# A change to a kernel

A Trainium2 kernel in raw Bass. Each change is traced through the code before it is run; then its result is given, and at the end why.

## The inputs

From the reference program:

~~~python
D_MODEL = 1024
BATCH = 1
SEQ = 1024
DEPTH = 2
DEC_BATCH = 8
DEC_SEQ = 8
PAST_LEN = 1024
PAGE_SIZE = 128
HEAD_DIM = 64
N_EVEN = (DEPTH + 1) // 2
N_ODD = DEPTH // 2
NSA_HEADS = 8
NSA_KV = 2
NSA_REP = NSA_HEADS // NSA_KV
CMP_STRIDE = 16
CMP_BLOCK = 2 * CMP_STRIDE
CMP_HIDDEN = 2 * HEAD_DIM
SEL_BLOCK = 64
N_SELECT = 16
WINDOW = 512
Q_BLOCK = 128
ROPE_DIM = HEAD_DIM // 4
ROPE_THETA = 500000.0
RWKV_HEADS = 8
RWKV_WIDTH = RWKV_HEADS * HEAD_DIM
LORA_W = 64
LORA_A = 64
LORA_G = 128
RWKV_GN_EPS = 64e-5
GLA_HEADS = 4
GLA_DK = D_MODEL // 2 // GLA_HEADS
GLA_DV = D_MODEL // GLA_HEADS
GLA_RANK = 16
GLA_TAU = 16.0
GLA_CHUNK = 64
D_FF = ((8 * D_MODEL // 3 + 255) // 256) * 256
NSA_Q = NSA_HEADS * HEAD_DIM
NSA_KVW = 3 * 2 * NSA_KV * HEAD_DIM
NSA_IN = NSA_Q + NSA_KVW + 3 * NSA_HEADS
RWKV_IN = 3 * RWKV_WIDTH + LORA_W + LORA_A + LORA_G
EVEN_IN = NSA_IN + RWKV_IN
MIX_WIDTH = NSA_Q + RWKV_WIDTH
GLA_KW = GLA_HEADS * GLA_DK
GLA_VW = GLA_HEADS * GLA_DV
~~~

The reference program's inputs, by name, type and shape:

~~~text
x_prompt: float32 [1, 1024, 1024]
x_sample: float32 [8, 8, 1024]
cache_nsa_kv: float32 [1, 80, 128, 4, 2, 64]
cache_nsa_win: float32 [1, 8, 512, 2, 2, 64]
state_rwkv: float32 [1, 8, 8, 64, 64]
state_rwkv_shift: float32 [1, 8, 1792]
state_gla: float32 [1, 8, 4, 128, 256]
page_table: int32 [8, 8]
norm_mix: float32 [2, 1024]
norm_ffn: float32 [2, 1024]
w_in_even: float32 [1, 1024, 3096]
nsa_qnorm: float32 [1, 64]
nsa_knorm: float32 [1, 3, 64]
cmp_w1: float32 [1, 2, 32, 64, 128]
cmp_w2: float32 [1, 2, 128, 64]
cmp_pe: float32 [1, 2, 32, 64]
rwkv_mu: float32 [1, 1792]
rwkv_w0: float32 [1, 512]
rwkv_wB: float32 [1, 64, 512]
rwkv_a0: float32 [1, 512]
rwkv_aB: float32 [1, 64, 512]
rwkv_gB: float32 [1, 128, 512]
rwkv_kk: float32 [1, 512]
rwkv_ka: float32 [1, 512]
rwkv_rk: float32 [1, 8, 64]
rwkv_ln_w: float32 [1, 512]
rwkv_ln_b: float32 [1, 512]
w_out_even: float32 [1, 1024, 1024]
w_in_odd: float32 [1, 1024, 3088]
gla_gate_up: float32 [1, 16, 512]
gla_gate_b: float32 [1, 512]
gla_norm: float32 [1, 256]
w_out_odd: float32 [1, 1024, 1024]
ffn_gate: float32 [2, 1024, 2816]
ffn_up: float32 [2, 1024, 2816]
ffn_down: float32 [2, 2816, 1024]
~~~

## The kernel

This version passes the check below. Parts that the changes do not touch are left out, as marked.

~~~python
from contextlib import ExitStack
import numpy as np
import concourse.bass as bass
from concourse import mybir
F32 = mybir.dt.float32
F32R = mybir.dt.float32r
I32 = mybir.dt.int32
ALU = mybir.AluOpType
ACT = mybir.ActivationFunctionType
AX = mybir.AxisListType.X
ds = bass.ds
P = 128
D = 1024
KT = D // P
NP = 1024
NB, SS = 8, 8
NS = NB * SS
TOK = NP + NS
HD = 64
FF = 2816
FT = FF // P
PARTS = ((0, 5), (5, 5), (10, 4), (14, 4), (18, 4))
CH = ((0, 384), (384, 384), (768, 320))
NCMP = 63
# ... lines 25 to 29 left out
RT = 14
# ... lines 31 to 60 left out
    half = 8
# ... lines 62 to 73 left out
        self.sem = ctx.enter_context(nc.semaphore(name))
        self.waited = {}
    def mark(self, instruction):
        instruction.then_inc(self.sem, 1)
    def next(self, engine, n=1):
        who = str(engine.engine)
        self.waited[who] = self.waited.get(who, 0) + n
        engine.wait_ge(self.sem, self.waited[who])
# ... lines 82 to 84 left out
    sb = lambda name, shape: ctx.enter_context(nc.sbuf_tensor(name, shape, F32))
    sem = lambda n: ctx.enter_context(nc.semaphore(n))
    param = sb("param", [P, sum(n for _, n in PARAMS)])
    col, at = {}, 0
# ... lines 89 to 99 left out
    g.ps = ctx.enter_context(nc.psum_tensor("ps", [P, 8, 512], F32))
    return g
def allocate_mixer(g, ctx, shapes):
    sb = lambda name, shape: ctx.enter_context(g.nc.sbuf_tensor(name, shape, F32))
    layer = g.layer
    const = sb(f"const{layer}", [P, sum(int(np.prod(s[1:])) for s in shapes.values())])
    items, at = {}, 0
# ... lines 107 to 118 left out
        def _(sp):
            for c, (o, n) in enumerate(CH):
                sp.dma_start(g.resid[:, :, o:o + n], d.x[:, :, o:o + n]).then_inc(g.tokens_moved, 16)
            sp.dma_start(g.param[:, :], d.param).then_inc(g.tokens_moved, 16)
            sp.wait_ge(g.tokens_moved, 64)
        @block.gpsimd
        def _(pool):
            pool.memset(g.mean[:, :], 1.0 / D)
def rmsnorm(g, name, gain, out, const=None):
# ... lines 128 to 130 left out
    with ExitStack() as ctx:
        sq = ctx.enter_context(nc.sbuf_tensor(name + "sq", [P, 2, KT, 384], F32))
        rs = ctx.enter_context(nc.sbuf_tensor(name + "rs", [P, 3, 384], F32))
        normed = ctx.enter_context(nc.sbuf_tensor(name + "normed", [P, KT if pair else 1, 384], F32))
        block = ctx.enter_context(nc.Block())
        if const is not None:
            @block.sync
            def _(sp):
                sp.dma_start(g.const[:, :], const).then_inc(g.const_here, 16)
                sp.wait_ge(g.const_here, 16 * (g.layer + 1))
# ... lines 141 to 156 left out
        def _(pe):
            for c, (o, n) in enumerate(CH):
                s.squared.next(pe)
                for k in range(KT):
                    mm = pe.matmul(g.ps[:, c, 0:n], g.mean[:, :], sq[:, c % 2, k, 0:n], start=(k == 0), stop=(k == KT - 1))
                s.mean_ready.mark(mm)
# ... lines 163 to 189 left out
        sb = lambda n, shape, dt=F32: ctx.enter_context(nc.sbuf_tensor(name + n, shape, dt))
        NF = PARTS[0][1]
        wg, wu = sb("wg", [P, KT, P]), sb("wu", [P, KT, P])
# ... lines 193 to 197 left out
        silu, prod = sb("silu", [P, TOK]), sb("prod", [P, TOK])
        hh, hl = sb("hh", [P, NF, TOK], F32R), sb("hl", [P, NF, TOK], F32R)
        flat = lambda x: x.rearrange("p a n -> p (a n)")
        block = ctx.enter_context(nc.Block())
        @block.sync
        def _(sp):
            sp.dma_start(wg[:, :, :], w_gate[0]).then_inc(s.gate_here, 16)
            sp.dma_start(wu[:, :, :], w_up[0]).then_inc(s.up_here, 16)
            with sp.Fori(1, FT) as i:
                sp.wait_ge(s.gate_lo, i + F0)
                sp.dma_start(wg[:, :, :], w_gate[ds(i, 1)].rearrange("a p k n -> (a p) k n")).then_inc(s.gate_here, 16)
                sp.wait_ge(s.up_lo, i + F0)
                sp.dma_start(wu[:, :, :], w_up[ds(i, 1)].rearrange("a p k n -> (a p) k n")).then_inc(s.up_here, 16)
# ... lines 211 to 337 left out
    here = (s.here0, s.here1)
# ... lines 339 to 343 left out
        block = ctx.enter_context(nc.Block())
        @block.sync
        def _(sp):
            sp.dma_start(act_in[:, first:KT, :], waiting).then_inc(g.acts_here, 16)
            for t in range(2):
                sp.dma_start(wo[t][:, :, :], w[t]).then_inc(here[t], 16)
            with sp.Fori(1, KT // 2) as i:
                for t in range(2):
                    sp.wait_ge(s.lo, 2 * i + (T0 + t - 1))
                    sp.dma_start(wo[t][:, :, :], w[ds(2 * i + t, 1)].rearrange("a p k n -> (a p) k n")).then_inc(here[t], 16)
        @block.gpsimd
        def _(pool):
            with pool.Fori(0, KT // 2) as i:
                for t in range(2):
                    pool.wait_ge(s.hi, 2 * i + T0 + t + 1)
                    pool.tensor_tensor(ol[t][:, :, :], wo[t][:, :, :], oh[t][:, :, :].bitcast(F32), ALU.subtract).then_inc(s.lo, 1)
# ... lines 360 to 398 left out
def nsa_project(g, d):
# ... lines 400 to 402 left out
    with ExitStack() as ctx:
        sem = lambda s: ctx.enter_context(nc.semaphore("np_" + s))
        sb = lambda s, shape: ctx.enter_context(nc.sbuf_tensor("np_" + s, shape, F32))
# ... lines 406 to 412 left out
        product, squared, summed, root, scaled = sem("product"), sem("squared"), sem("summed"), sem("root"), sem("scaled")
        freed_a, freed_v = sem("freed_a"), sem("freed_v")
        normed, turned, moved, stored = sem("normed"), sem("turned"), sem("moved"), [sem("stored0"), sem("stored1")]
        block = ctx.enter_context(nc.Block())
# ... lines 417 to 481 left out
        def _(dve):
# ... lines 483 to 486 left out
            for t, R in tiles:
# ... lines 488 to 514 left out
                dve.tensor_tensor(v[:, :, 8:16], rot[0:R, 2], rot[0:R, 3], ALU.add).then_inc(normed, 1)
# ... lines 516 to 519 left out
def nsa_compress(g, d):
    nc = g.nc
# ... lines 522 to 541 stand in the diff
            for i in range(4):
                src = d.kv[i * 256:(i + 1) * 256, :].rearrange("(p e) c -> p e c", e=2)
                for s in range(4):
                    at = 384 * (s // 2) + 64 * (s % 2)
                    sp.dma_start(rows[:, i, s, :].rearrange("p (e c) -> p e c", e=2), src[:, :, at:at + 64]).then_inc(rows_here, 16)
            sp.dma_start(w1[:, :, :, :], d.cmp_w1).then_inc(w_here, 16)
# ... lines 548 to 561 stand in the diff
            for s in range(2):
# ... lines 563 to 566 left out
            for s in range(4):
                for i in range(4):
                    mm = pe.transpose(g.ps[:, s, i * P:(i + 1) * P], rows[:, i, s, :], g.ident)
# ... lines 570 to 595 stand in the diff
            hidden(0)
            for s in range(4):
                if s + 1 < 4:
                    hidden(s + 1)
                if s >= 1:
                    pe.wait_ge(c_out, s)
                compressed(s)
        @block.scalar
        def _(act):
            act.wait_ge(biased, 1)
            act.activation(bias[:, :], g.ps[:, 4, 0:2], ACT.Copy).then_inc(bias_ready, 1)
            act.wait_ge(bias_ready, 1)
            for s in range(4):
                act.wait_ge(h_done, s + 1)
# ... lines 610 to 632 stand in the diff
    def keys(t, part):
# ... lines 634 to 644 left out
    past = [sum(1 for s in steps if s[0] < i) for i in range(len(items) + 1)]
    with ExitStack() as ctx:
        sem = lambda s: ctx.enter_context(nc.semaphore("na_" + s))
        sb = lambda s, shape: ctx.enter_context(nc.sbuf_tensor("na_" + s, shape, F32))
# ... lines 649 to 656 left out
        block = ctx.enter_context(nc.Block())
# ... lines 658 to 819 left out
def nsa_sample(g, d):
    nc = g.nc
    with ExitStack() as ctx:
        sem = lambda s: ctx.enter_context(nc.semaphore("ns_" + s))
        sb = lambda s, shape: ctx.enter_context(nc.sbuf_tensor("ns_" + s, shape, F32))
        past = [sb("past0", [P, 8, 2 * P]), sb("past1", [P, 8, 2 * P])]
        win = [sb("win0", [P, 4, 2 * P]), sb("win1", [P, 4, 2 * P])]
        newv = sb("newv", [SS, NB, 2 * P])
        gate = sb("gate", [P, 4, 3])
        qs = sb("qs", [P, NB, 32])
# ... lines 830 to 838 left out
        pt = ctx.enter_context(nc.sbuf_tensor("ns_pages", [1, NB * 8], I32))
        pt_here, small_here, gates_out, queries = sem("pt_here"), sem("small_here"), sem("gates_out"), sem("queries")
        past_here = [sem("past_here0"), sem("past_here1")]
        scored, maxed, cmp_exp, cmp_norm, cmp_turned, cmp_moved = (sem(s) for s in
            ("scored", "maxed", "cmp_exp", "cmp_norm", "cmp_turned", "cmp_moved"))
        imp_row, imp_moved, imp_sum, dropped, expd = (sem(s) for s in ("imp_row", "imp_moved", "imp_sum", "dropped", "expd"))
        turned, moved, summed, mixed, o_turned, o_out = (sem(s) for s in ("turned", "moved", "summed", "mixed", "o_turned", "o_out"))
        block = ctx.enter_context(nc.Block())
# ... lines 847 to 861 stand in the diff
                    sp.wait_ge(summed, b // 2)
                for i in range(8):
# ... lines 864 to 869 stand in the diff
                for j in range(4):
                    b, gr = 2 * i + j // 2, j % 2
                    yield j, b, gr, qs[64 * gr:64 * gr + 64, b, :]
            pe.wait_ge(queries, 1)
            for i in range(4):
                for j, b, gr, q in combos(i):
                    if gr == 0:
                        pe.wait_ge(past_here[b % 2], 9 * 16 * (i + 1))
# ... lines 878 to 899 left out
                for a in range(14):
# ... lines 901 to 905 left out
                    if a == 11:
# ... lines 907 to 912 stand in the diff
                    fv = slice(P + 64 * gr, P + 64 * gr + 64)
# ... lines 914 to 1013 left out
    sb = lambda name, shape: ctx.enter_context(g.nc.sbuf_tensor(name, shape, F32))
# ... lines 1015 to 1017 left out
    g.gates = sb("gates", [P, 9, 24])
    g.kcT = sb("kcT", [P, 9, NCMP])
    g.vc = sb("vc", [P, 9, 2, HD])
RWKV_GROUPS = [(0, 4), (4, 4), (8, 4), (12, 4), (16, 1)]
def rwkv_mix(g, d):
# ... lines 1023 to 1028 stand in the diff
            lw=sb("lw", [P, 2, 512]),
            shift=sb("shift", [P, RT, NB]), last=sb("last", [P, RT, 9]),
            raw=sb("raw", [P, TOK]),
            r=sb("r", [P, TOK]), k=sb("k", [P, TOK]), v=sb("v", [P, TOK]),
            ar=sb("ar", [P, 17, 2, 64]),
            bt=sb("bt", [P, TOK]), kt=sb("kt", [P, TOK]), cum=sb("cum", [P, TOK]),
# ... lines 1035 to 1044 stand in the diff
        s = signals(nc, ctx, "rw_", "product raw_ready mixed_in za_ready kk_squared kk_summed kk_root "
# ... lines 1046 to 1048 left out
        small, st_here, stored = (ctx.enter_context(nc.semaphore("rw_" + n)) for n in ("small", "st_here", "stored"))
# ... lines 1050 to 1060 left out
            def _(sp):
                sp.dma_start(d.last, b.last[:, :, :]).then_inc(small, 16)
                sp.wait_ge(small, 48)
# ... lines 1064 to 1069 left out
        def _(sp):
            if i == 0:
                sp.dma_start(b.lw[:, :, :].rearrange("p a n -> p (a n)"), d.lora).then_inc(small, 16)
                sp.dma_start(b.shift[:, :, :], d.shift).then_inc(small, 16)
                sp.dma_start(b.w[0][:, :, :], d.w_rwkv[0]).then_inc(w_here[0], 16)
            if i + 1 < RT:
                sp.dma_start(b.w[(i + 1) % 2][:, :, :], d.w_rwkv[i + 1]).then_inc(w_here[(i + 1) % 2], 16)
        @block.tensor
        def _(pe):
            pe.wait_ge(w_here[i % 2], 16 * (i // 2 + 1))
            for k in range(KT):
                for c, (o, n) in enumerate(CH):
                    mm = pe.matmul(g.ps[:, c, 0:n], b.w[i % 2][:, k, :], g.act[:, k, o:o + n], start=(k == 0), stop=(k == KT - 1))
            s.product.mark(mm)
# ... lines 1084 to 1113 left out
def rwkv_prepare(g, d, b, s, j, st_here):
# ... lines 1115 to 1117 left out
    ps3 = lambda first: [(g.ps[:, first + c, 0:n], o, n) for c, (o, n) in enumerate(CH)]
    with nc.Block() as block:
        @block.sync
        def _(sp):
            sp.dma_start(b.st8[:, :, :], d.srwkv[j]).then_inc(st_here, 16)
# ... lines 1123 to 1156 left out
        def _(dve):
# ... lines 1158 to 1194 left out
            dve.tensor_copy(b.endp[:, 16:24].unsqueeze(2), b.e[:, NP:TOK].rearrange("p (b q) -> p b q", q=SS)[:, :, 7:8])
# ... lines 1196 to 1206 stand in the diff
                        at, art = b.ar[h, c0 + c, 0, :], b.ar[h, c0 + c, :, :].rearrange("p a t -> p (a t)")
                        tri = g.ps[h, c // 2, 256 * (c % 2):256 * (c % 2) + 256]
# ... lines 1209 to 1211 left out
                        for x, src in enumerate((at, b.bt[h, t], b.kt[h, t], b.v[h, t])):
# ... lines 1213 to 1329 stand in the diff
            sp.dma_start(d.rw_p[j], b.st[:, :]).then_inc(stored, 16)
            sp.dma_start(d.rw_s[j], b.st8[:, :, :]).then_inc(stored, 16)
            sp.wait_ge(stored, 48 * j + 32)
def rwkv_finish(g, d, b, s, j, stored):
    nc = g.nc
    col = lambda name: g.col[name][:, j:j + 1]
    ps3 = lambda first: [(g.ps[:, first + c, 0:n], o, n) for c, (o, n) in enumerate(CH)]
    with nc.Block() as block:
# ... lines 1338 to 1349 left out
        def _(act):
            s.var_ready.next(act)
            for p, o, n in ps3(0):
                a = act.activation(b.cum[:, o:o + n], p, ACT.Sqrt, bias=g.col["gneps"], scale=1.0 / HD)
            s.var_root.mark(a)
# ... lines 1355 to 1374 left out
        def _(sp):
            s.gated.next(sp)
            sp.dma_start(d.rwkv_out[:, j, :], b.y[:, :]).then_inc(stored, 16)
            sp.wait_ge(stored, 48 * (j + 1))
def gla_mix(g, d):
    nc = g.nc
    with ExitStack() as ctx:
        sb = lambda s, shape: ctx.enter_context(nc.sbuf_tensor("gl_" + s, shape, F32))
        b = names(
            wq=sb("wq", [P, KT, P]), wk=sb("wk", [P, KT, P]), wv=sb("wv", [P, KT, 256]), wgd=sb("wgd", [P, KT, 16]),
            up=sb("up", [16, 512]), gd=sb("gd", [16, TOK]),
            q=sb("q", [P, TOK]), k=sb("k", [P, TOK]), v=sb("v", [P, 9, 256]), cum=sb("cum", [P, TOK]), e=sb("e", [P, TOK]),
# ... lines 1387 to 1395 stand in the diff
            def _(sp):
                sp.dma_start(b.wgd[:, :, :], d.w_gla_gd).then_inc(here, 16)
                sp.dma_start(b.up[:, :], d.gate_up).then_inc(here, 16)
            @block.tensor
            def _(pe):
                pe.wait_ge(here, 32)
                for k in range(KT):
                    for c, (o, n) in enumerate(CH):
                        mm = pe.matmul(g.ps[0:16, c, 0:n], b.wgd[:, k, :], g.act[:, k, o:o + n], start=(k == 0), stop=(k == KT - 1))
                s.gd_ready.mark(mm)
            @block.scalar
            def _(act):
                s.gd_ready.next(act)
                for c, (o, n) in enumerate(CH):
                    act.activation(b.gd[:, o:o + n], g.ps[0:16, c, 0:n], ACT.Copy)
# ... lines 1411 to 1417 stand in the diff
    with nc.Block() as block:
        @block.sync
        def _(sp):
            sp.dma_start(b.wk[:, :, :], d.w_gla_qk[4 + h]).then_inc(here, 16)
# ... lines 1422 to 1427 stand in the diff
            for p, o, n in ps3(0):
                mm = pe.matmul(p, b.up[:, h * P:h * P + P], b.gd[:, o:o + n], start=True, stop=True)
            s.logit.mark(mm)
            pe.wait_ge(here, 32 + 64 * h + 32)
# ... lines 1432 to 1439 left out
            for t in range(9):
# ... lines 1441 to 1443 left out
                for k in range(KT):
# ... lines 1445 to 1450 stand in the diff
            act.activation(b.e[:, :], b.cum[:, :], ACT.Abs)
# ... lines 1452 to 1464 left out
            for i in range(4):
# ... lines 1466 to 1471 stand in the diff
            for p, o, n in ps3(0):
# ... lines 1473 to 1506 left out
def gla_chunks(g, d, b, s, h, stored):
    nc = g.nc
    with nc.Block() as block:
# ... lines 1510 to 1597 left out
        def _(sp):
            s.state.next(sp, 17)
# ... lines 1600 to 1616 stand in the diff
            sp.wait_ge(stored, 64 * (h + 1))
        @block.tensor
        def _(pe):
            s.squared.next(pe)
            for x in range(2):
# ... lines 1622 to 1635 stand in the diff
            s.squared.mark(act.activation(sq[1][:, :], b.o[:, 1, :], ACT.Square))
            s.mean_ready.next(act)
# ... lines 1638 to 1648 stand in the diff
            dve.reciprocal(b.e[:, :], b.e[:, :])
            dve.drain()
            for x in range(2):
# ... lines 1652 to 1659 stand in the diff
    with ExitStack() as ctx:
# ... lines 1661 to 1688 left out
        def _(sp):
            sp.dma_start(d.y, g.resid[:, :, :]).then_inc(g.tokens_moved, 16)
            sp.dma_start(d.win_rows, d.cache_win_rows[:, 8:512, :]).then_inc(g.tokens_moved, 16)
            sp.wait_ge(g.tokens_moved, 64 + 32)
# ... lines 1693 to 1705 left out
    kv = w[:, 512:1280].reshape(D, 3, 2, P)
# ... lines 1707 to 1757 left out
    kv = np.concatenate([k, v], axis=2)
    rows, win = kv[:, 0:2].reshape(TOK, 4, 2, HD), kv[:, 2]
    win_s = np.concatenate([o["win_rows"].reshape(NB, 504, 2, 2, HD), win[NP:].reshape(NB, SS, 2, 2, HD)], axis=1)
    last = o["last"].transpose(2, 1, 0).reshape(9, RT * P)
    order = np.concatenate([np.arange(1536, 1792)] + [np.arange(P) + 512 * s + P * j for j in range(4) for s in range(3)])
    last = last[:, np.argsort(order)]
# ... lines 1764 to 1769 left out
~~~

## The check

Each version is built for the chip and then run in the instruction-level simulator with its race detector on. The run must end, and the outputs must be finite and agree with the reference within bounds. A version can fail by a data race, a semaphore race, a deadlock, NaN or inf, wrong values, a read of memory that it has not written, or a refusal by the build. The simulator fills memory that was never written with NaN and refuses most reads of bytes that still belong to an earlier tile.

## Change 1, to the kernel above

~~~diff
--- before.py
+++ after.py
@@ -522,20 +522,31 @@
     with ExitStack() as ctx:
         sem = lambda s: ctx.enter_context(nc.semaphore("nc_" + s))
         sb = lambda s, shape: ctx.enter_context(nc.sbuf_tensor("nc_" + s, shape, F32))
-        past = [sb("past0", [P, NB, 512]), sb("past1", [P, NB, 512])]
+        past = [sb(f"past{i}", [P, NB, 512]) for i in range(2)]
         rows = sb("rows", [P, 4, 4, P])
         pairs = sb("pairs", [P, 4, 512])
         w1 = sb("w1", [P, 2, 16, P])
         w2 = sb("w2", [P, 2, HD])
         pe_in = sb("pe", [P, 2, 16])
         bias = sb("bias", [P, 2])
-        hid = sb("hid", [P, 2, 9, NCMP])
+        hid = sb("hid", [P, 2, NB + 2, NCMP])
         pt = ctx.enter_context(nc.sbuf_tensor("nc_pages", [1, NB * 8], I32))
         w_here, rows_here, pt_here = sem("w_here"), sem("rows_here"), sem("pt_here")
-        past_here = [sem("past_here0"), sem("past_here1")]
+        past_here = [[sem(f"past_here{of}{i}") for i in range(2)] for of in range(2)]
         turned, moved, biased, bias_ready = sem("turned"), sem("moved"), sem("biased"), sem("bias_ready")
         h_done, h_out, c_done, c_out = sem("h_done"), sem("h_out"), sem("c_done"), sem("c_out")
         block = ctx.enter_context(nc.Block())
+        def pages(eng, of):
+            for s in range(4):
+                if s >= 2:
+                    eng.wait_ge(h_done, s - 1)
+                for b in (2 * of, 2 * of + 1):
+                    for i in range(8):
+                        at = (4 * (s % 2) + b) * 8 + i
+                        page = eng.value_load(pt[0:1, at:at + 1], min_val=0, max_val=79)
+                        eng.dma_start(past[s % 2][:, 2 * b:2 * b + 2, i * 64:(i + 1) * 64],
+                                      d.cache_cmp[ds(page, 1), :, 2 * (s // 2):2 * (s // 2) + 2, :].rearrange("a p g n -> (a p) g n"))\
+                           .then_inc(past_here[of][s % 2], 16)
         @block.sync
         def _(sp):
             sp.dma_start(pt[:, :], d.pages).then_inc(pt_here, 16)
@@ -548,14 +559,11 @@
             sp.dma_start(w2[:, :, :], d.cmp_w2).then_inc(w_here, 16)
             sp.dma_start(pe_in[:, :, :], d.cmp_pe).then_inc(w_here, 16)
             sp.wait_ge(pt_here, 16)
-            for s in range(4):
-                if s >= 2:
-                    sp.wait_ge(h_done, s - 1)
-                for b in range(NB):
-                    for i in range(8):
-                        page = sp.value_load(pt[0:1, b * 8 + i:b * 8 + i + 1], min_val=0, max_val=79)
-                        sp.dma_start(past[s % 2][:, b, i * 64:(i + 1) * 64],
-                                     d.cache_cmp[ds(page, 1), :, s, :].rearrange("a p n -> (a p) n")).then_inc(past_here[s % 2], 16)
+            pages(sp, 0)
+        @block.gpsimd
+        def _(pool):
+            pool.wait_ge(pt_here, 16)
+            pages(pool, 1)
         @block.tensor
         def _(pe):
             pe.wait_ge(w_here, 48)
@@ -570,26 +578,32 @@
                 mm.then_inc(turned, 1)
             pe.wait_ge(moved, 4)
             def hidden(s):
-                pe.wait_ge(past_here[s % 2], 64 * 16 * (s // 2 + 1))
+                for of in range(2):
+                    pe.wait_ge(past_here[of][s % 2], 16 * 16 * (s // 2 + 1))
                 if s >= 2:
                     pe.wait_ge(h_out, s - 1)
                 b = 2 * (s % 2)
                 for l in range(16):
                     w = w1[:, s // 2, l, :]
-                    pe.matmul(g.ps[:, b, 0:504].rearrange("p (a n) -> p a n", n=NCMP), w, past[s % 2][:, :, l:l + 497:8],
-                              start=(l == 0), stop=(l == 15))
-                    mm = pe.matmul(g.ps[:, b + 1, 0:NCMP], w, pairs[:, s, l:l + 497:8], start=(l == 0), stop=(l == 15))
+                    mm = pe.matmul(g.ps[:, b, 0:504].rearrange("p (a n) -> p a n", n=NCMP), w, past[s % 2][:, :, l:l + 497:8],
+                                   start=(l == 0), stop=(l == 15))
+                    if s % 2 == 0:
+                        mm = pe.matmul(g.ps[:, b + 1, 0:2 * NCMP].rearrange("p (a n) -> p a n", n=NCMP), w, pairs[:, s:s + 2, l:l + 497:8],
+                                       start=(l == 0), stop=(l == 15))
                 mm.then_inc(h_done, 1)
             def compressed(s):
                 pe.wait_ge(h_out, s + 1)
-                q = 64 * (s % 2)
+                prompt = s % 2 == 0
+                if s == 0:
+                    pe.wait_ge(bias_ready, 1)
                 if s < 2:
-                    if s == 0:
-                        pe.wait_ge(bias_ready, 1)
-                    pe.matmul(g.ps[q:q + 64, 6, 0:504], w2[:, 0, :], hid[:, s % 2, 0:8, :].rearrange("p a n -> p (a n)"), start=True, stop=True)
-                    mm = pe.matmul(g.ps[q:q + 64, 7, 0:NCMP], w2[:, 0, :], hid[:, s % 2, 8, :], start=True, stop=True)
+                    for gr in range(2):
+                        q = slice(64 * gr, 64 * gr + 64)
+                        mm = pe.matmul(g.ps[q, 6, 0:252].rearrange("p (a n) -> p a n", n=NCMP), w2[:, 0, :], hid[:, s % 2, gr:8:2, :], start=True, stop=True)
+                        if prompt:
+                            mm = pe.matmul(g.ps[q, 7, 0:NCMP], w2[:, 0, :], hid[:, s % 2, 8 + gr, :], start=True, stop=True)
                 else:
-                    for b in range(9):
+                    for b in range(10 if prompt else 8):
                         mm = pe.matmul(g.ps[0:NCMP, 4 + b // 8, 64 * (b % 8):64 * (b % 8) + 64], hid[:, s % 2, b, :], w2[:, 1, :],
                                        start=True, stop=True)
                 mm.then_inc(c_done, 1)
@@ -610,23 +624,28 @@
                 if s >= 2:
                     act.wait_ge(c_done, s - 1)
                 b = 2 * (s % 2)
-                act.activation(hid[:, s % 2, 0:8, :].rearrange("p a n -> p (a n)"), g.ps[:, b, 0:504], ACT.Gelu_apprx_tanh, bias=bias[:, s // 2:s // 2 + 1])
-                act.activation(hid[:, s % 2, 8, :], g.ps[:, b + 1, 0:NCMP], ACT.Gelu_apprx_tanh, bias=bias[:, s // 2:s // 2 + 1])\
-                   .then_inc(h_out, 1)
+                h = hid[:, s % 2, :, :].rearrange("p a n -> p (a n)")
+                a = act.activation(h[:, 0:504], g.ps[:, b, 0:504], ACT.Gelu_apprx_tanh, bias=bias[:, s // 2:s // 2 + 1])
+                if s % 2 == 0:
+                    a = act.activation(h[:, 504:630], g.ps[:, b + 1, 0:126], ACT.Gelu_apprx_tanh, bias=bias[:, s // 2:s // 2 + 1])
+                a.then_inc(h_out, 1)
         @block.vector
         def _(dve):
             for s in range(4):
                 dve.wait_ge(turned, s + 1)
                 dve.tensor_copy(pairs[:, s, :], g.ps[:, s, :]).then_inc(moved, 1)
             for s in range(4):
-                q = 64 * (s % 2)
                 dve.wait_ge(c_done, s + 1)
+                half = slice(4 * (s % 2), 4 * (s % 2) + 4)
                 if s < 2:
-                    dve.tensor_copy(g.kcT[q:q + 64, 0:8, :], g.ps[q:q + 64, 6, 0:504].rearrange("p (a n) -> p a n", n=NCMP))
-                    dve.tensor_copy(g.kcT[q:q + 64, 8, :], g.ps[q:q + 64, 7, 0:NCMP]).then_inc(c_out, 1)
+                    m = dve.tensor_copy(g.kcT[:, half, :], g.ps[:, 6, 0:252].rearrange("p (a n) -> p a n", n=NCMP))
+                    if s == 0:
+                        m = dve.tensor_copy(g.kcT[:, 8, :], g.ps[:, 7, 0:NCMP])
                 else:
-                    dve.tensor_copy(g.vc[0:NCMP, 0:8, s % 2, :], g.ps[0:NCMP, 4, :].rearrange("p (a n) -> p a n", n=HD))
-                    dve.tensor_copy(g.vc[0:NCMP, 8, s % 2, :], g.ps[0:NCMP, 5, 0:HD]).then_inc(c_out, 1)
+                    m = dve.tensor_copy(g.vc[0:NCMP, half, :, :], g.ps[0:NCMP, 4, :].rearrange("p (a x n) -> p a x n", x=2, n=HD))
+                    if s == 2:
+                        m = dve.tensor_copy(g.vc[0:NCMP, 8, :, :], g.ps[0:NCMP, 5, 0:P].rearrange("p (x n) -> p x n", n=HD))
+                m.then_inc(c_out, 1)
 def nsa_prompt(g, d):
     nc = g.nc
     items = [(t, h, part) for t in range(8) for h in range(8) for part in range(2)]
@@ -847,15 +866,6 @@
         @block.sync
         def _(sp):
             sp.dma_start(pt[:, :], d.pages).then_inc(pt_here, 16)
-            sp.dma_start(newv[:, :, 0:2 * P], d.kv[NP:TOK, 512:768].rearrange("(b q) c -> q b c", q=SS)).then_inc(small_here, 16)
-            sp.dma_start(d.gate_rows, g.gates[0:NS, 8, :]).then_inc(gates_out, 16)
-            sp.wait_ge(gates_out, 16)
-            for i in range(4):
-                for b2 in range(2):
-                    for h in range(8):
-                        r0 = 64 * b2 + 8 * h
-                        sp.dma_start(gate[r0:r0 + 8, i, :], d.gate_rows[(2 * i + b2) * 8:(2 * i + b2) * 8 + 8, 3 * h:3 * h + 3])\
-                          .then_inc(small_here, 16)
             sp.wait_ge(pt_here, 16)
             for b in range(NB):
                 if b >= 2:
@@ -864,6 +874,17 @@
                     page = sp.value_load(pt[0:1, b * 8 + i:b * 8 + i + 1], min_val=0, max_val=79)
                     sp.dma_start(past[b % 2][:, i, :], d.cache_slc[ds(page, 1), :, :].rearrange("a p n -> (a p) n")).then_inc(past_here[b % 2], 16)
                 sp.dma_start(win[b % 2][:, :, :], d.cache_win[b]).then_inc(past_here[b % 2], 16)
+        @block.gpsimd
+        def _(pool):
+            pool.dma_start(newv[:, :, 0:2 * P], d.kv[NP:TOK, 512:768].rearrange("(b q) c -> q b c", q=SS)).then_inc(small_here, 16)
+            pool.dma_start(d.gate_rows, g.gates[0:NS, 8, :]).then_inc(gates_out, 16)
+            pool.wait_ge(gates_out, 16)
+            for i in range(4):
+                for b2 in range(2):
+                    for h in range(8):
+                        r0 = 64 * b2 + 8 * h
+                        pool.dma_start(gate[r0:r0 + 8, i, :], d.gate_rows[(2 * i + b2) * 8:(2 * i + b2) * 8 + 8, 3 * h:3 * h + 3])\
+                          .then_inc(small_here, 16)
         @block.tensor
         def _(pe):
             def combos(i):
@@ -907,6 +928,8 @@
                         mm.then_inc(turned, 1)
                 mm.then_inc(turned, 1)
                 pe.wait_ge(moved, i + 1)
+                if i == 0:
+                    pe.wait_ge(small_here, 65 * 16)
                 for j, b, gr, q in combos(i):
                     rows = slice(32 * j, 32 * j + 32)
                     f = slice(64 * gr, 64 * gr + 64)
@@ -1023,6 +1046,7 @@
     nc = g.nc
     with ExitStack() as ctx:
         sb = lambda s, shape: ctx.enter_context(nc.sbuf_tensor("rw_" + s, shape, F32))
+        two = lambda s, shape: [sb(f"{s}{i}", shape) for i in range(2)]
         b = names(
             w=[sb("w0", [P, KT, P]), sb("w1", [P, KT, P])],
             lora=sb("lora", [P, 2, TOK]),
@@ -1035,10 +1059,11 @@
             lw_=sb("logw", [P, TOK]), a=sb("a", [P, TOK]), e=sb("e", [P, TOK]), kk=sb("kkn", [P, TOK]),
             bonus=sb("bonus", [P, TOK]), y=sb("y", [P, TOK]),
             endp=sb("endp", [P, 16 + NB]),
-            tok=sb("tok", [P, 4, 4, 64]),
-            tri=sb("tri", [P, 4, 4, 64]),
-            low=sb("low", [P, 4, 64]), up=sb("up", [P, 4, 2, 64]),
-            wg=sb("wg", [P, 4, 2, 64]),
+            tok=two("tok", [P, 4, 4, 64]),
+            tri=two("tri", [P, 4, 4, 64]),
+            up=two("up", [P, 4, 2, 64]),
+            wg=two("wg", [P, 4, 2, 64]),
+            low=sb("low", [P, 4, 64]),
             u=sb("u", [P, 64]), st=sb("st", [P, 64]), st8=sb("st8", [P, NB, 64]),
             m8=sb("m8", [P, 3, NB, 64]),
         )
@@ -1196,11 +1221,12 @@
 def rwkv_chunks(g, d, b, s, j, st_here, stored):
     nc = g.nc
     halves = [slice(0, 64), slice(64, P)]
+    GR = len(RWKV_GROUPS)
     with nc.Block() as block:
         @block.tensor
         def _(pe):
-            for c0, n in RWKV_GROUPS:
-                sampled = c0 == 16
+            def scores(i):
+                c0, n = RWKV_GROUPS[i]
                 for c in range(n):
                     t = slice(64 * (c0 + c), 64 * (c0 + c) + 64)
                     for h in halves:
@@ -1213,117 +1239,169 @@
                             o = 256 * (c % 2) + 64 * x
                             mm = pe.matmul(g.ps[h, 3 + c // 2, o:o + 64], src, g.id2[h, :], start=True, stop=True)
                 s.scored.mark(mm)
-                for level in range(6):
-                    s.masked.next(pe)
-                    for c in range(n):
-                        for h in halves:
-                            low, up = b.low[h, c, :], b.up[h, c, :, :].rearrange("p a t -> p (a t)")
-                            mm = pe.matmul(g.ps[h, 5, P * c:P * c + P], low, up, start=True, stop=True)
-                            if level < 5:
-                                mm = pe.matmul(g.ps[h, 6, 64 * c:64 * c + 64], b.up[h, c, 0, :], low, start=True, stop=True)
-                    s.powers.mark(mm)
+            def inverse(i, level):
+                n = RWKV_GROUPS[i][1]
+                up_, tok, tri = b.up[i % 2], b.tok[i % 2], b.tri[i % 2]
+                if level > 6:
+                    return
                 s.masked.next(pe)
-                s.tokens.next(pe)
+                if level == 6:
+                    s.tokens.next(pe)
                 for c in range(n):
                     for h in halves:
-                        pe.matmul(g.ps[h, 5, P * c:P * c + 64], b.tok[h, c, 0, :], b.up[h, c, 1, :], start=True, stop=True)
-                        mm = pe.matmul(g.ps[h, 5, P * c + 64:P * c + P], b.tri[h, c, 2, :], b.tok[h, c, 3, :], start=True, stop=True)
-                s.wg_ready.mark(mm)
-                s.wg_out.next(pe)
+                        if level == 6:
+                            pe.matmul(g.ps[h, 5, P * c:P * c + 64], tok[h, c, 0, :], up_[h, c, 1, :], start=True, stop=True)
+                            mm = pe.matmul(g.ps[h, 5, P * c + 64:P * c + P], tri[h, c, 2, :], tok[h, c, 3, :], start=True, stop=True)
+                            continue
+                        low, up = b.low[h, c, :], up_[h, c, :, :].rearrange("p a t -> p (a t)")
+                        mm = pe.matmul(g.ps[h, 5, P * c:P * c + P], low, up, start=True, stop=True)
+                        if level < 5:
+                            mm = pe.matmul(g.ps[h, 6, 64 * c:64 * c + 64], up_[h, c, 0, :], low, start=True, stop=True)
+                (s.wg_ready if level == 6 else s.powers).mark(mm)
+            def through(i, c):
+                sampled = i == GR - 1
+                if c == 0:
+                    s.wg_out.next(pe)
+                else:
+                    s.s_out.next(pe)
+                for h in halves:
+                    pu = g.ps[h, 7, 0:64]
+                    pe.matmul(pu, b.up[i % 2][h, c, 1, :], b.wg[i % 2][h, c, 1, :], start=True, stop=False)
+                    if sampled:
+                        for q in range(NB):
+                            mm = pe.matmul(pu, b.m8[h, 0, q, :], b.st8[h, q, :], start=False, stop=(q == NB - 1))
+                    else:
+                        mm = pe.matmul(pu, b.wg[i % 2][h, c, 0, :], b.st[h, :], start=False, stop=True)
+                s.u_ready.mark(mm)
+            def update(i, c):
+                c0, n = RWKV_GROUPS[i]
+                sampled = i == GR - 1
+                tok, tri = b.tok[i % 2], b.tri[i % 2]
+                s.u_out.next(pe)
+                for h in halves:
+                    if sampled:
+                        for q in range(NB):
+                            ps = g.ps[h, 2, 64 * q:64 * q + 64]
+                            pe.matmul(ps, b.m8[h, 2, q, :], b.u[h, :], start=True, stop=False)
+                            pe.matmul(ps, b.m8[h, 1, q, :], tok[h, c, 3, :], start=False, stop=False)
+                            mm = pe.matmul(ps, g.id2[h, :], b.st8[h, q, :], start=False, stop=True)
+                    else:
+                        ps = g.ps[h, 7, 64:P]
+                        pe.matmul(ps, tok[h, c, 1, :], b.u[h, :], start=True, stop=False)
+                        pe.matmul(ps, tok[h, c, 2, :], tok[h, c, 3, :], start=False, stop=False)
+                        mm = pe.matmul(ps, g.id2[h, :], b.st[h, :], start=False, stop=True)
+                s.s_ready.mark(mm)
+                if sampled:
+                    s.m8_s.next(pe)
+                for h in halves:
+                    py = g.ps[h, 7, 256 + 64 * c:256 + 64 * c + 64]
+                    pe.matmul(py, b.u[h, :], tri[h, c, 1, :], start=True, stop=False)
+                    pe.matmul(py, tok[h, c, 3, :], tri[h, c, 3, :], start=False, stop=False)
+                    if sampled:
+                        for q in range(NB):
+                            mm = pe.matmul(py, b.st8[h, q, :], b.m8[h, 1, q, :], start=False, stop=(q == NB - 1))
+                    else:
+                        mm = pe.matmul(py, b.st[h, :], b.ar[h, c0 + c, 1, :], start=False, stop=True)
+                s.y_ready.mark(mm)
+            scores(0)
+            for level in range(7):
+                inverse(0, level)
+            for i, (c0, n) in enumerate(RWKV_GROUPS):
+                if i + 1 < GR:
+                    scores(i + 1)
                 for c in range(n):
-                    for h in halves:
-                        pu = g.ps[h, 6, 0:64]
-                        pe.matmul(pu, b.up[h, c, 1, :], b.wg[h, c, 1, :], start=True, stop=False)
-                        if sampled:
-                            for q in range(NB):
-                                mm = pe.matmul(pu, b.m8[h, 0, q, :], b.st8[h, q, :], start=False, stop=(q == NB - 1))
-                        else:
-                            mm = pe.matmul(pu, b.wg[h, c, 0, :], b.st[h, :], start=False, stop=True)
-                    s.u_ready.mark(mm)
-                    s.u_out.next(pe)
-                    for h in halves:
-                        if sampled:
-                            for q in range(NB):
-                                ps = g.ps[h, 2, 64 * q:64 * q + 64]
-                                pe.matmul(ps, b.m8[h, 2, q, :], b.u[h, :], start=True, stop=False)
-                                pe.matmul(ps, b.m8[h, 1, q, :], b.tok[h, c, 3, :], start=False, stop=False)
-                                mm = pe.matmul(ps, g.id2[h, :], b.st8[h, q, :], start=False, stop=True)
-                        else:
-                            ps = g.ps[h, 2, 0:64]
-                            pe.matmul(ps, b.tok[h, c, 1, :], b.u[h, :], start=True, stop=False)
-                            pe.matmul(ps, b.tok[h, c, 2, :], b.tok[h, c, 3, :], start=False, stop=False)
-                            mm = pe.matmul(ps, g.id2[h, :], b.st[h, :], start=False, stop=True)
-                    s.s_ready.mark(mm)
-                    if sampled:
-                        s.m8_s.next(pe)
-                    for h in halves:
-                        py = g.ps[h, 7, 64 * c:64 * c + 64]
-                        pe.matmul(py, b.u[h, :], b.tri[h, c, 1, :], start=True, stop=False)
-                        pe.matmul(py, b.tok[h, c, 3, :], b.tri[h, c, 3, :], start=False, stop=False)
-                        if sampled:
-                            for q in range(NB):
-                                mm = pe.matmul(py, b.st8[h, q, :], b.m8[h, 1, q, :], start=False, stop=(q == NB - 1))
-                        else:
-                            mm = pe.matmul(py, b.st[h, :], b.ar[h, c0 + c, 1, :], start=False, stop=True)
-                    s.y_ready.mark(mm)
-                    s.s_out.next(pe)
+                    through(i, c)
+                    if i + 1 < GR:
+                        inverse(i + 1, 2 * c)
+                    update(i, c)
+                    if i + 1 < GR:
+                        inverse(i + 1, 2 * c + 1)
+                s.s_out.next(pe)
                 s.y_out.next(pe)
         @block.scalar
         def _(act):
-            for c0, n in RWKV_GROUPS:
+            def tokens(i):
+                n = RWKV_GROUPS[i][1]
                 s.scored.next(act)
                 for q in range(0, n, 2):
                     m = min(2, n - q)
-                    a = act.activation(b.tok[:, q:q + m, :, :].rearrange("p a x t -> p (a x t)"), g.ps[:, 3 + q // 2, 0:256 * m], ACT.Copy)
+                    a = act.activation(b.tok[i % 2][:, q:q + m, :, :].rearrange("p a x t -> p (a x t)"), g.ps[:, 3 + q // 2, 0:256 * m], ACT.Copy)
                 s.tokens.mark(a)
-                s.y_ready.next(act, n)
-                s.y_out.mark(act.activation(b.y[:, 64 * c0:64 * (c0 + n)], g.ps[:, 7, 0:64 * n], ACT.Copy))
+            tokens(0)
+            for i, (c0, n) in enumerate(RWKV_GROUPS):
+                if i + 1 < GR:
+                    tokens(i + 1)
+                s.s_out.next(act, n)
+                s.y_out.mark(act.activation(b.y[:, 64 * c0:64 * (c0 + n)], g.ps[:, 7, 256:256 + 64 * n], ACT.Copy))
         @block.vector
         def _(dve):
-            dve.memset(b.st[:, :], 0.0)
-            dve.wait_ge(st_here, 16 * (j + 1))
-            for c0, n in RWKV_GROUPS:
-                sampled = c0 == 16
-                above, upto, below = (g.above8, g.upto8, g.below8) if sampled else (g.above, g.upto, g.below)
+            def masks(i):
+                n = RWKV_GROUPS[i][1]
+                above, upto, below = (g.above8, g.upto8, g.below8) if i == GR - 1 else (g.above, g.upto, g.below)
                 over = lambda m: m.unsqueeze(1).to_broadcast([P, n, 64])
+                to, up_ = b.tri[i % 2], b.up[i % 2]
                 s.scored.next(dve)
                 tri = g.ps[:, 0:2, :].rearrange("p a (c x t) -> p (a c) x t", x=4, t=64)[:, 0:n]
-                for x, m in enumerate((above, upto, above, upto)):
-                    dve.tensor_tensor(b.tri[:, 0:n, x, :], tri[:, :, x, :], over(m), ALU.mult)
-                dve.tensor_tensor(b.up[:, 0:n, 0, :], tri[:, :, 0, :], over(above), ALU.mult)
-                dve.tensor_copy(b.up[:, 0:n, 1, :], over(g.id2))
-                s.masked.mark(dve.tensor_tensor(b.low[:, 0:n, :], g.ps[:, 2, 0:64 * n].rearrange("p (c t) -> p c t", t=64), over(below), ALU.mult))
-                for level in range(6):
+                dve.tensor_tensor(up_[:, 0:n, 0, :], tri[:, :, 0, :], over(above), ALU.mult)
+                dve.tensor_copy(up_[:, 0:n, 1, :], over(g.id2))
+                dve.tensor_tensor(b.low[:, 0:n, :], g.ps[:, 2, 0:64 * n].rearrange("p (c t) -> p c t", t=64), over(below), ALU.mult)
+                for x, m in ((1, upto), (2, above), (3, upto)):
+                    last = dve.tensor_tensor(to[:, 0:n, x, :], tri[:, :, x, :], over(m), ALU.mult)
+                s.masked.mark(last)
+            def inverse(i, level):
+                n = RWKV_GROUPS[i][1]
+                up_, tok, wg = b.up[i % 2], b.tok[i % 2], b.wg[i % 2]
+                if level > 6:
+                    return
+                if level < 6:
                     s.powers.next(dve)
                     up = g.ps[:, 5, 0:P * n].rearrange("p (c x t) -> p c x t", x=2, t=64)
-                    m = dve.tensor_tensor(b.up[:, 0:n, 1, :], b.up[:, 0:n, 1, :], up[:, :, 1, :], ALU.add)
+                    m = dve.tensor_tensor(up_[:, 0:n, 1, :], up_[:, 0:n, 1, :], up[:, :, 1, :], ALU.add)
                     if level < 5:
-                        dve.tensor_copy(b.up[:, 0:n, 0, :], up[:, :, 0, :])
+                        dve.tensor_copy(up_[:, 0:n, 0, :], up[:, :, 0, :])
                         m = dve.tensor_copy(b.low[:, 0:n, :], g.ps[:, 6, 0:64 * n].rearrange("p (c t) -> p c t", t=64))
                     s.masked.mark(m)
+                    return
                 s.wg_ready.next(dve)
-                m = dve.tensor_copy(b.wg[:, 0:n, :, :].rearrange("p c x t -> p (c x t)"), g.ps[:, 5, 0:P * n])
-                if sampled:
+                m = dve.tensor_copy(wg[:, 0:n, :, :].rearrange("p c x t -> p (c x t)"), g.ps[:, 5, 0:P * n])
+                if i == GR - 1:
                     dve.drain()
                     eight = lambda x: x.unsqueeze(1).to_broadcast([P, NB, 64])
                     rows = g.brow.unsqueeze(2).to_broadcast([P, NB, 64])
-                    dve.tensor_tensor(b.m8[:, 0, :, :], eight(b.wg[:, 0, 0, :]), g.bcol, ALU.mult)
-                    dve.tensor_tensor(b.m8[:, 1, :, :], eight(b.tok[:, 0, 2, :]), rows, ALU.mult)
-                    m = dve.tensor_tensor(b.m8[:, 2, :, :], eight(b.tok[:, 0, 1, :]), rows, ALU.mult)
+                    dve.tensor_tensor(b.m8[:, 0, :, :], eight(wg[:, 0, 0, :]), g.bcol, ALU.mult)
+                    dve.tensor_tensor(b.m8[:, 1, :, :], eight(tok[:, 0, 2, :]), rows, ALU.mult)
+                    m = dve.tensor_tensor(b.m8[:, 2, :, :], eight(tok[:, 0, 1, :]), rows, ALU.mult)
                 s.wg_out.mark(m)
+            def through(i, c):
+                s.u_ready.next(dve)
+                s.u_out.mark(dve.tensor_copy(b.u[:, :], g.ps[:, 7, 0:64]))
+            def update(i, c):
+                c0 = RWKV_GROUPS[i][0]
+                s.s_ready.next(dve)
+                if i == GR - 1:
+                    s.m8_s.mark(dve.tensor_tensor(b.m8[:, 1, :, :], b.ar[:, 16, 1, :].unsqueeze(1).to_broadcast([P, NB, 64]), g.bcol, ALU.mult))
+                    s.y_ready.next(dve)
+                    m = dve.tensor_tensor(b.st8[:, :, :], g.ps[:, 2, :].rearrange("p (q t) -> p q t", t=64),
+                                          b.endp[:, 16:24].unsqueeze(2).to_broadcast([P, NB, 64]), ALU.mult)
+                else:
+                    s.y_ready.next(dve)
+                    m = dve.tensor_scalar(b.st[:, :], g.ps[:, 7, 64:P], b.endp[:, c0 + c:c0 + c + 1], None, ALU.mult)
+                s.s_out.mark(m)
+            dve.memset(b.st[:, :], 0.0)
+            dve.wait_ge(st_here, 16 * (j + 1))
+            masks(0)
+            for level in range(7):
+                inverse(0, level)
+            for i, (c0, n) in enumerate(RWKV_GROUPS):
+                if i + 1 < GR:
+                    masks(i + 1)
                 for c in range(n):
-                    s.u_ready.next(dve)
-                    s.u_out.mark(dve.tensor_copy(b.u[:, :], g.ps[:, 6, 0:64]))
-                    s.s_ready.next(dve)
-                    if sampled:
-                        s.m8_s.mark(dve.tensor_tensor(b.m8[:, 1, :, :], eight(b.ar[:, 16, 1, :]), g.bcol, ALU.mult))
-                        s.y_ready.next(dve)
-                        m = dve.tensor_tensor(b.st8[:, :, :], g.ps[:, 2, :].rearrange("p (q t) -> p q t", t=64),
-                                              b.endp[:, 16:24].unsqueeze(2).to_broadcast([P, NB, 64]), ALU.mult)
-                    else:
-                        s.y_ready.next(dve)
-                        m = dve.tensor_scalar(b.st[:, :], g.ps[:, 2, 0:64], b.endp[:, c0 + c:c0 + c + 1], None, ALU.mult)
-                    s.s_out.mark(m)
+                    through(i, c)
+                    if i + 1 < GR:
+                        inverse(i + 1, 2 * c)
+                    update(i, c)
+                    if i + 1 < GR:
+                        inverse(i + 1, 2 * c + 1)
         @block.sync
         def _(sp):
             s.s_out.next(sp, 17)
@@ -1387,9 +1465,10 @@
             qs=sb("qs", [P, TOK]), ks=sb("ks", [P, TOK]), qe=sb("qe", [P, TOK]), kd=sb("kd", [P, TOK]),
             ref=sb("ref", [P, 2, 24]), dec=sb("dec", [P, 24]),
             at=sb("at", [P, 2, 64]), kt=sb("kt", [P, 2, P]), kt8=sb("kt8", [NS, NB, P]),
-            st=sb("st", [P, 4, 256]), st8=sb("st8", [P, NB, 256]), o=sb("o", [P, 2, TOK]))
+            st=sb("st", [P, 4, 256]), st8=sb("st8", [P, NB, 256]), o=sb("o", [P, 2, TOK]),
+            gate=sb("gate", [P, 2, TOK]))
         s = signals(nc, ctx, "gl_", "gd_ready gd_out product q_out v_ready v_out logit x_ready soft cum_ready exp_ready exp_read scored turned_out "
-                    "outer state o_ready o_out squared mean_ready root r_ready r_out gated")
+                    "outer state o_ready o_out squared mean_ready root r_ready gated")
         here, v_here, st_here, stored = (ctx.enter_context(nc.semaphore("gl_" + n)) for n in ("here", "v_here", "st_here", "stored"))
         with nc.Block() as block:
             @block.sync
@@ -1411,7 +1490,7 @@
         for h in range(4):
             gla_project(g, d, b, s, h, here, v_here, st_here)
             gla_chunks(g, d, b, s, h, stored)
-            gla_finish(g, d, b, s, h, here, stored)
+            gla_finish(g, d, b, s, h, stored)
 def gla_project(g, d, b, s, h, here, v_here, st_here):
     nc = g.nc
     ps3 = lambda first: [(g.ps[:, first + c, 0:n], o, n) for c, (o, n) in enumerate(CH)]
@@ -1422,6 +1501,9 @@
             sp.dma_start(b.wq[:, :, :], d.w_gla_qk[h]).then_inc(here, 16)
             sp.dma_start(b.wv[:, :, :], d.w_gla_v[h]).then_inc(v_here, 16)
             sp.dma_start(b.st8[:, :, :], d.sgla[h]).then_inc(st_here, 16)
+            for x, w in enumerate((b.wk, b.wq)):
+                s.product.next(sp)
+                sp.dma_start(w[:, :, :], d.w_gla_r[2 * h + x]).then_inc(here, 16)
             sp.wait_ge(st_here, 16 * (h + 1))
         @block.tensor
         def _(pe):
@@ -1445,6 +1527,13 @@
                     mm = pe.matmul(g.ps[0:R, 6 + t % 2, 0:256], g.act[:, k, t * P:t * P + R], b.wv[:, k, :], start=(k == 0), stop=(k == KT - 1))
                 s.v_ready.mark(mm)
             s.v_out.next(pe, 2)
+            s.q_out.next(pe)
+            pe.wait_ge(here, 32 + 64 * h + 64)
+            for x, w in enumerate((b.wk, b.wq)):
+                for k in range(KT):
+                    for p, o, n in ps3(3 * x):
+                        mm = pe.matmul(p, w[:, k, :], g.act[:, k, o:o + n], start=(k == 0), stop=(k == KT - 1))
+                s.r_ready.mark(mm)
         @block.scalar
         def _(act):
             s.x_ready.next(act)
@@ -1466,6 +1555,10 @@
                 s.cum_ready.next(act)
                 s.exp_ready.mark(act.activation(b.e[:, :], b.e[:, :], ACT.Exp))
             act.activation(b.dec[:, :], b.ref[:, 1, :], ACT.Exp)
+            for x in range(2):
+                s.r_ready.next(act)
+                for p, o, n in ps3(3 * x):
+                    act.activation(b.gate[:, x, o:o + n], p, ACT.Silu)
         @block.vector
         def _(dve):
             s.logit.next(dve)
@@ -1600,17 +1693,13 @@
             sp.dma_start(d.gl_p[h], b.st[:, 0, :]).then_inc(stored, 16)
             sp.dma_start(d.gl_s[h], b.st8[:, :, :]).then_inc(stored, 16)
             sp.wait_ge(stored, 64 * h + 32)
-def gla_finish(g, d, b, s, h, here, stored):
+def gla_finish(g, d, b, s, h, stored):
     nc = g.nc
     ps3 = lambda first: [(g.ps[:, first + c, 0:n], o, n) for c, (o, n) in enumerate(CH)]
-    w = (b.wq, b.wk)
-    silu = (b.qs, b.ks)
     sq = (b.qe, b.kd)
     with nc.Block() as block:
         @block.sync
         def _(sp):
-            for x in range(2):
-                sp.dma_start(w[x][:, :, :], d.w_gla_r[2 * h + x]).then_inc(here, 16)
             for x in range(2):
                 s.gated.next(sp)
                 sp.dma_start(d.gla_out[:, 2 * h + x, :], b.o[:, x, :]).then_inc(stored, 16)
@@ -1622,14 +1711,6 @@
                 for p, o, n in ps3(0):
                     mm = pe.matmul(p, g.ones, sq[x][:, o:o + n], start=(x == 0), stop=(x == 1))
             s.mean_ready.mark(mm)
-            pe.wait_ge(here, 64 * (h + 1) + 32)
-            for x in range(2):
-                if x == 1:
-                    s.root.next(pe)
-                for k in range(KT):
-                    for p, o, n in ps3(3 - 3 * x):
-                        mm = pe.matmul(p, w[x][:, k, :], g.act[:, k, o:o + n], start=(k == 0), stop=(k == KT - 1))
-                s.r_ready.mark(mm)
         @block.scalar
         def _(act):
             act.activation(sq[0][:, :], b.o[:, 0, :], ACT.Square)
@@ -1638,11 +1719,6 @@
             for p, o, n in ps3(0):
                 a = act.activation(b.e[:, o:o + n], p, ACT.Sqrt, bias=g.col["eps"], scale=1.0 / 256)
             s.root.mark(a)
-            for x in range(2):
-                s.r_ready.next(act)
-                for p, o, n in ps3(3 - 3 * x):
-                    a = act.activation(silu[x][:, o:o + n], p, ACT.Silu)
-                s.r_out.mark(a)
         @block.vector
         def _(dve):
             s.root.next(dve)
@@ -1652,8 +1728,7 @@
                 dve.scalar_tensor_tensor(b.o[:, x, :], b.o[:, x, :], g.col["gn"][:, x:x + 1], b.e[:, :], ALU.mult, ALU.mult)
             dve.drain()
             for x in range(2):
-                s.r_out.next(dve)
-                s.gated.mark(dve.tensor_tensor(b.o[:, x, :], b.o[:, x, :], silu[x][:, :], ALU.mult))
+                s.gated.mark(dve.tensor_tensor(b.o[:, x, :], b.o[:, x, :], b.gate[:, x, :], ALU.mult))
 def split_buffers(g, ctx, name):
     return [ctx.enter_context(g.nc.sbuf_tensor(name + part, [P, KT, TOK], F32R)) for part in ("_high", "_low")]
 def program(nc, d, shapes):
~~~

### Trace

1. Hunks in order.
   - `nsa_compress`: `past` filled by two queues, slot 2b+group; `past_here` becomes 2x2; `hid` holds 10 rows; new shapes in banks 0 to 7; `kcT` and `vc` written by half.
   - `nsa_sample`: `newv`, `gate_rows` and `gate` DMAs move to the Pool queue; PE gains a `small_here` wait.
   - `rwkv_mix`: `tok`, `tri`, `up`, `wg` doubled.
   - `rwkv_chunks`: group i+1's inverse is interleaved with group i's chain; u, state and y share bank 7.
   - `gla_*`: gate projection moves into `gla_project` with new buffer `gate`; `r_out` is gone.

2. Page counts. `pages(eng, of)` runs b in (2of, 2of+1) with 8 pages each, so 16 DMAs per s per queue, or 256. `hidden` waits 16*16*(s//2+1): 256 at s=0, 1 and 512 at s=2, 3, on both queues. Refill s=2 waits `h_done` 1 and s=3 waits 2. Those marks follow PE's full-count wait, so no early completion of a later batch can fill an earlier count. Queue 0 writes slots 0..3 and queue 1 writes 4..7, which are disjoint. Pool waits `pt_here` before its loads.

3. Which data is where? s=0 holds samples 0..3 keys, s=1 samples 4..7 keys, and s=2, 3 values. The source slice `2*(s//2):+2` gives both groups, and `w1[:, s//2]` agrees. The step l:l+497:8 gives 63 entries, the last at 15+496=511. `pairs[:, s:s+2]` at s=0 and 2 gives both prompt groups, 126 columns in bank 1.

4. Hidden banks: s=0 uses 0,1; s=1 uses 2; s=2 uses 0,1 after `h_out` 1; s=3 uses bank 2 after `h_out` 2. ACT reads 504 and then 126 columns into h[504:630], with 10*63=630. `hid[0]` is rewritten at s=2 after `c_done` 1. Odd s leaves rows 8, 9 alone, and `compressed` reads them only if `prompt`.

5. Compressed keys: `hid[:, s%2, gr:8:2, :]` is 4x63, into partitions 64gr, bank 6, columns 0:252. The two starts hit different quadrants, so neither clears the other's bits. DVE copies to `kcT[:, half, :]`, and row 8 only at s=0. Compressed(1) waits `c_out` 1. Values: ten 64-column blocks, eight in bank 4 and two in bank 5, matching "(a x n)" with x the group. At s=3 only bank 4 is rewritten, after `c_out` 3. Every row 0..8 of both tensors is written.

6. Sample block: 1 + 4*2*8 = 65 DMAs on `small_here`, and PE waits 65*16. Pool itself waits only on `gates_out`, raised by its own DMA, so no cycle arises. `gate_rows` is re-read only after that count. The other consumers of `small_here` are in left-out lines; the total is unchanged for them.

7. RWKV signal totals per j. `masked`: masks 1 + levels 0..5 gives 7 per group; PE takes 7. `powers` 6 and 6. `tokens`, `wg_ready` and `wg_out` 1 each. `s_out`: 17 marks; PE takes n-1 in `through` plus one at the end, ACT takes n, SP takes 17. `y_ready` 17, and DVE takes 17. `y_out` 5 and 5. All return level, so the next j starts aligned.

8. Order, i=0, c=0: PE scores(1), through (u_ready), inverse(1,0) needing masks(1), update needing u_out, inverse(1,1) needing DVE's level 0. DVE: masks(1), u copy, level 0, state, level 1. No wait points backwards. At c=3, PE level 6 needs level 5's mark (made at c=2) and tokens(1), which ACT runs at loop start before waiting for `s_out`. Level 7 returns on both engines. At i=3 the one-chunk group 4 still gets levels 0..6, since group 3 has four chunks. At i=4 nothing follows.

9. Can scores(i+1) overwrite unread scores? PE has passed inverse(i,6), which waited for `masked` and `tokens`. The new `masked.mark(last)` sits on the last `tri` product, so all reads of banks 0..2 precede it. `tri` x=0 is no longer written, and the readers use x=1, 2, 3 only.

10. Double buffers: masks(i+1) writes the slots of group i-1. It waits scored(i+1), which PE marks after all of group i-1's through and update. ACT's `tok` write and DVE's later `wg` write follow the same mark. `low` is single; its last reader, level 4 of group i (level 5 reads it too), precedes scores(i+1) on PE.

11. Bank 7 holds u 0:64, state 64:128 and y 256:512. Does a start wipe an open sum? Each group of matmuls finishes before the next start, and clearing touches bits, not data, so older y columns survive. For collisions, the u copy is closed by `u_out` before PE's state matmuls. DVE reads the state only after `y_ready`, and PE reenters after `s_out`. ACT reads y after `s_out` n, when DVE has read the state, and PE waits `y_out`. Banks 5 and 6 alternate through powers and masked. Sampled bank 2 is used after masks(4), with no scores left.

12. Sampled part: m8 is built after the `wg` copy and a drain, and `wg_out` is on its last write. m8[1] is replaced after `s_ready`, and PE waits `m8_s`. st8 is overwritten after `y_ready`. `u` is rewritten only after PE's y product, by queue order and `u_ready`.

13. Space: four doubled buffers add 12288 bytes. The printed RWKV buffers sum to 121624; with resid and act at 34816 each that is 191256, plus 7740 for gates, kcT and vc if live. Constants are in left-out lines, so the full total cannot be formed; some 14 KB remain. GLA gains 8704 on a set of about 94 KB.

14. GLA weights: `here` is 32+64h+32 after wk, wq and +64 after the r weights, which cannot be issued before `product`. SP reloads wk at the first product and wq at the second. Whether the left-out lines mark in that order, twice per head, is not visible; loading wk first agrees with it. The r order is the same on DMA and PE, and `2*h + x` lands in `gate[:, x]`.

15. r products use banks 0..2 and 3..5, after one `q_out`. The number and place of `q_out` marks are left out; one mark after both copies would close it. The logit product in banks 0..2 is waited by DVE, with `s.logit.next(dve)`. ACT's silu reads follow `r_ready`, and x=0 and x=1 use separate banks. The last silu is unmarked, like `dec` before it, and the next use lies beyond the Block's end.

16. Finish: `r_out`'s mark and wait are both removed, as is PE's `root` wait, which guarded bank reuse by a removed matmul. Nobody writes `gate` between project and finish in the printed lines. DVE drains before the gating product.

17. Weighing: no printed line gives a fault. The riskiest access is the r matmul into banks 0..5, closed by `s.q_out.next(pe)` if its mark covers both copies. In RWKV the riskiest is bank 7, closed by `s.y_ready.next(dve)` and `s.y_out.next(pe)`. The forecast is a pass, with some doubt over the unseen GLA lines and space.

Verdict before the run: it passes the check (chance of passing: 80 in 100).

### Result

The version passed the check.

## Why change 1 passed

A near version failed with a data race:

~~~text
RaceCondition: Single-core race (core 0)
READ(ns_newv) without proper synchronization with prior op WRITE(ns_newv) that updates ns_small_here to 16, but this READ only waited on ns_small_here >= 0. The prior op is SDMA packets on SWDGE queue 0 (qPoolDynamic) engines 0,1,2,3,4,5,6,7 (#64 on engine 0).
Prior Instruction I-16320 :  PL DMACopy out=[dt.float32@ns_newv_set:[[2048, 8], [256, 8], [1, 256]]] in=[dt.float32@out_kv_set+786944:[[768, 8], [6144, 8], [1, 256]]] queue=qPoolDynamic mode=Copy oob_is_err=True cce_op=AluOpType.bypass single_packet=False ant_dge_precooked=False  update:S[ns_small_here]+=16
[cut]
~~~

From that version to this one:

~~~diff
--- before.py
+++ after.py
@@ -929,4 +929,6 @@
                 mm.then_inc(turned, 1)
                 pe.wait_ge(moved, i + 1)
+                if i == 0:
+                    pe.wait_ge(small_here, 65 * 16)
                 for j, b, gr, q in combos(i):
                     rows = slice(32 * j, 32 * j + 32)
~~~

The rule, from the skill's DMA page and enforced by the message, is that a reader can count on a DMA's data having landed once it has awaited the DMA's full semaphore count; with no such wait, and nothing else that orders it after the DMA, it races.

The change moves the `newv` load from SP to Pool. Before, SP issued it ahead of the page loads whose `past_here` PE awaits. Likely this protected the old read: the page says an increment lands after every earlier write from that SDMA engine, a 128-partition load uses all 16, and SP had already waited `gates_out` before issuing those loads. Once Pool issues `newv`, nothing in SP's order places it before them.

What holds it now is `pe.wait_ge(small_here, 65 * 16)` at `i == 0`, before the products of the second `combos(i)` loop. Pool adds one `newv` load and 4*2*8 = 64 `gate` loads, each by 16, so 1040 is the full total and no subset of loads can meet it. Later trips need no new wait, since `newv` is loaded once.

The near version lacks exactly those two lines. Its message names a `READ(ns_newv)` that "only waited on ns_small_here >= 0" against the write on `qPoolDynamic`. The reading instruction is not printed; PE is likely, because the added wait is on PE. Behaviour on a chip: not run.

The trace in hindsight. The forecast was right. Step 6 decided it: 1 + 64 = 65 loads, and PE waits for `65 * 16`. It did not say that the move off SP's queue made this wait necessary, and step 17 ranked other accesses as riskier.

Step 10 is false in "its last reader, level 4 of group i": `low` is an operand of the first product at every level below 6, so level 5 is the last reader. It still precedes `scores(i+1)` on PE.

The space figures 121624, 191256 and 12288 recount correctly. Steps 14 and 15 rested on left-out lines for the `product` and `q_out` marks, and step 13 could not form the full total. The pass settles for the build and simulator that these hold; it settles nothing about the chip.

To carry over. When a load moves to another issuing queue, look for readers that were ordered only by a later load on the old queue, and check that each now awaits the moved load's own semaphore at its full count, or that something else orders it after the load.
